# A change to a kernel

A Trainium2 kernel in Tile for eight cores. Each change is traced through the code before it is run; then its result is given, and at the end why.

## The inputs

From the reference program:

~~~python
D_MODEL = 2048
BATCH = 1
SEQ = 256
DEPTH = 1
HEAD_DIM = 128
ATTN_WIDTH = D_MODEL // 2
N_ATTN_HEADS = ATTN_WIDTH // HEAD_DIM
CONV_WIDTH = D_MODEL - ATTN_WIDTH
CONV_K = 3
IN_WIDTH = 3 * ATTN_WIDTH + 3 * CONV_WIDTH
D_FF = ((8 * D_MODEL // 3 + 255) // 256) * 256
N_MOD = 9
Q_BLOCK = 128
FFN_RES = 0.5
EPS = 1e-6
kernel_name = "hymba_stickbreak_shortconv_macaron_adaln"
_drawn_inputs = setup_float32
def setup_float32(seed: int = 0) -> dict:
    key = jax.random.key(0)
    ks = jax.random.split(key, 13)
    f32 = jnp.float32
    def nrm(k, shape, scale):
        return jax.random.normal(k, shape, f32) * scale
    return {
        "x": nrm(ks[0], (BATCH, SEQ, D_MODEL), 1.0),
        "c": nrm(ks[1], (BATCH, D_MODEL), 1.0),
        "w_ada": nrm(ks[2], (DEPTH, D_MODEL, N_MOD * D_MODEL), 0.5 * D_MODEL ** -0.5),
        "b_ada": nrm(ks[3], (DEPTH, N_MOD * D_MODEL), 0.02),
        "w1_gu": nrm(ks[4], (DEPTH, D_MODEL, 2 * D_FF), D_MODEL ** -0.5),
        "w1_down": nrm(ks[5], (DEPTH, D_FF, D_MODEL), D_FF ** -0.5),
        "w_in": nrm(ks[6], (DEPTH, D_MODEL, IN_WIDTH), D_MODEL ** -0.5),
        "q_norm_w": 1.0 + nrm(ks[7], (DEPTH, HEAD_DIM), 0.02),
        "k_norm_w": 1.0 + nrm(ks[8], (DEPTH, HEAD_DIM), 0.02),
        "conv_w": nrm(ks[9], (DEPTH, CONV_K, CONV_WIDTH), CONV_K ** -0.5),
        "w_out": nrm(ks[10], (DEPTH, D_MODEL, D_MODEL), D_MODEL ** -0.5),
        "w2_gu": nrm(ks[11], (DEPTH, D_MODEL, 2 * D_FF), D_MODEL ** -0.5),
        "w2_down": nrm(ks[12], (DEPTH, D_FF, D_MODEL), D_FF ** -0.5),
    }
def setup_float32(seed=0):
    import zlib
    import numpy as np
    out = dict(_drawn_inputs(seed))
    spreads = {}
    factors = {'q_norm_w': 28.813, 'k_norm_w': 25.244}
    for name, (base, spread) in spreads.items():
        noise = np.random.default_rng([zlib.crc32(name.encode()), seed]).standard_normal(out[name].shape)
        drawn = base * np.exp(spread * noise) if base else spread * noise
        out[name] = __import__('jax').numpy.asarray(drawn.astype(out[name].dtype))
    for name, factor in factors.items():
        out[name] = (out[name] * factor).astype(out[name].dtype)
    return out
def setup_inputs():
    return {k: jnp.asarray(v).astype(jnp.bfloat16) for k, v in setup_float32(0).items()}
~~~

## The kernel

This version passes the check below.

~~~python
from concourse import mybir, bass
from concourse.libnrt import PhysicalAddress, get_dma_mask_from_physical, logical_to_physical_core_id
from concourse.kernels.custom_comms.operand import DstId, remote_transfer
BF = mybir.dt.bfloat16
F32 = mybir.dt.float32
ACT = mybir.ActivationFunctionType
ALU = mybir.AluOpType
ET = mybir.EngineType
EPS = 1e-6
D = 2048
FF = 704
QUEUE = 800000
def input_shard_spec():
    ax = ("core_a", "core_b", "hbm")
    return {"w1_down": (None, ax, None), "w2_down": (None, ax, None), "w_in": (None, None, "core_a")}
def kernel(tc, ins, outs):
    nc = tc.nc
    out = outs[0]
    pid = None
    issued = []
    def sync(a, b):
        tc.add_manual_dep(a.ins, b.ins.name, mybir.DependencyInfo(mybir.DependencyClass.Sync, mybir.DependencyReason.DATA), reason="order")
    def dma(out, in_, after=None):
        i = nc.sync.dma_start(out=out, in_=in_)
        if after is not None:
            sync(i, after)
        size = max(out.nbytes(), 1 << 15)
        ahead = 0
        for j, n in reversed(issued):
            ahead += n
            if ahead > QUEUE:
                sync(i, j)
                break
        issued.append((i, size))
        return i
    v, s, g, pe = nc.vector, nc.scalar, nc.gpsimd, nc.tensor
    with tc.sbuf_pool(name="sb", bufs=1) as sb, tc.psum_pool(name="pp", bufs=8) as pp:
        def ps(cols=512, dt=F32):
            return pp.tile([128, cols], dt, name="ps", tag="ps")
        def T(shape, dt, name, **kw):
            return sb.tile(shape, dt, name=name, **kw)
        r_ss = [T([128, 8, 2], F32, "r_ss0")]
        r_md = T([128, 8, 4], F32, "r_md")
        bufU = [T([128, 2048], BF, f"bufU{h}") for h in range(2)]
        bufP = [T([128, 2048], BF, f"bufP{h}") for h in range(2)]
        bufH = [T([128, 2080], BF, f"bufH{h}") for h in range(2)]
        view = lambda b, f: b[:, 0:8 * f].rearrange("p (r f) -> p r f", r=8)
        r_fin = [view(bufU[i], 256) for i in range(2)]
        r_a1 = [view(bufP[h], 256) for h in range(2)]
        r_a2 = r_a1
        r_mx = r_a1
        r_h2 = [view(bufH[h], 260 - 2 * h) for h in range(2)]
        r_h3 = [view(bufH[h], 258 + 2 * h) for h in range(2)]
        r_ss = [r[:] for r in r_ss]
        recvs = r_ss + [r_md[:]] + [b[:] for b in bufU + bufP + bufH]
        w_gu = T([128, 16, 2, FF], BF, "w_gu")
        w_mx = T([128, 16, 128], BF, "w_mx")
        w_dn = T([128, 6, D], BF, "w_dn")
        xf = T([128, 16, 768], BF, "xf", tag="w_in")[:].rearrange("p a b -> p (a b)")[:, 0:2 * D].rearrange("p (h n) -> p h n", h=2)
        w_out = T([128, 16, 256], BF, "w_out")
        ada = {}
        ORDER = [1, 0, 2, 4, 3, 5, 7, 6, 8]
        brow = T([128, 256], BF, "brow")
        xin = T([128, 2, 256], BF, "xin")
        cin = T([128, 16], BF, "cin")
        cw = T([128, 2, 3], BF, "cw")
        sel = T([128, 8], F32, "sel")
        isat = T([128, 1], F32, "isat")
        qkw = T([128, 2], BF, "qkw")
        def load_ada(k):
            m = ORDER[k]
            ada[k] = T([128, 16, 256], BF, f"ada{k}", tag=f"ada{k % 3}")
            for a in range(4):
                dma(out=ada[k][:, 4 * a:4 * a + 4, :], in_=ins["w_ada"][0].rearrange("(p k) n -> p k n", k=16)[:, 4 * a:4 * a + 4, bass.ds(pid * 256 + D * m, 256)])
        def load_gu(w, pairs=range(8), after=None, small=()):
            gv = w.rearrange("(k p) n -> p k n", p=128)
            todo = list(small)
            for q in pairs:
                for hf in range(2):
                    dma(out=w_gu[:, 2 * q:2 * q + 2, hf, :], in_=gv[:, 2 * q:2 * q + 2, bass.ds(pid * FF + 5632 * hf, FF)], after=after if (q, hf) == (0, 1) else None)
                    if todo:
                        todo.pop(0)()
        def load_x(q):
            dma(out=xf[:, :, 512 * q:512 * q + 512], in_=ins["x"][0].rearrange("(h p) n -> p h n", p=128)[:, :, 512 * q:512 * q + 512])
        def mix_gu():
            for q in range(2):
                for hf in range(2):
                    v.tensor_copy(w_mx[:, 8 * q:8 * q + 8, 64 * hf:64 * hf + 64], w_gu[:, 8 * q:8 * q + 8, hf, 640:704])
        def load_dn(w, c0=0):
            for c in range(c0, 5):
                for e in range(2):
                    dma(out=w_dn[:, c, 1024 * e:1024 * e + 1024], in_=w[128 * c:128 * c + 128, 1024 * e:1024 * e + 1024])
            dma(out=w_dn[64:128, 5, :], in_=w[640:704, :])
        def load_cw(a):
            dma(out=cw[:, a, :], in_=ins["conv_w"][0].rearrange("k n -> n k")[bass.ds((pid & 3) * 256 + 128 * a, 128), :])
        small = [
            lambda: load_x(1),
            lambda: None,
            lambda: None,
            lambda: load_x(2),
            lambda: load_cw(0),
            lambda: load_x(3),
            lambda: load_cw(1),
            lambda: dma(out=qkw[:, 0:1], in_=ins["q_norm_w"].rearrange("o n -> n o")),
            lambda: dma(out=qkw[:, 1:2], in_=ins["k_norm_w"].rearrange("o n -> n o")),
            lambda: dma(out=isat[:], in_=sel[:, bass.ds(pid, 1)]),
        ]
        v.memset(brow[:], 0.0)
        v.memset(sel[:, 0:4], 1.0)
        v.memset(sel[:, 4:8], 0.0)
        v.memset(w_dn[0:64, 5, :], 0.0)
        s.dma_start(out=xf[:, :, 0:512], in_=ins["x"][0].rearrange("(h p) n -> p h n", p=128)[:, :, 0:512])
        s.dma_start(out=cin[:], in_=ins["c"][0].rearrange("(p k) -> p k", k=16))
        pid = nc.sync.partition_id()
        dma(out=xin[:], in_=ins["x"][0].rearrange("(h p) n -> p h n", p=128)[:, :, bass.ds(pid * 256, 256)])
        load_ada(0)
        dma(out=brow[0:9, :], in_=ins["b_ada"][0].rearrange("(m n) -> m n", m=9)[:, bass.ds(pid * 256, 256)])
        load_ada(1)
        def load_in(w_in):
            inv = ins["w_in"][0].rearrange("(k p) n -> p k n", p=128)
            for ty in range(3):
                for a in range(4):
                    dma(out=w_in[:, 4 * a:4 * a + 4, 256 * ty:256 * ty + 256], in_=inv[:, 4 * a:4 * a + 4, bass.ds((pid & 3) * 256 + 1024 * ty, 256)])
        def load_out():
            for a in range(4):
                dma(out=w_out[:, 4 * a:4 * a + 4, :], in_=ins["w_out"][0].rearrange("(k p) n -> p k n", p=128)[:, 4 * a:4 * a + 4, bass.ds(pid * 256, 256)])
        ident = T([128, 128], BF, "ident")
        identF = T([128, 128], F32, "identF")
        oneD = T([128, 128], BF, "oneD")
        onesF = T([128, 128], F32, "onesF")
        ones1 = T([128, 1], BF, "ones1")
        nhalf = T([128, 4], F32, "nhalf")
        maskM = T([128, 128], BF, "maskM")
        zer = T([128, 257], F32, "zer")
        s.preload_act_table(ACT.Silu)
        g.memset(identF[:], 0.0)
        g.affine_select(out=identF[:], in_=identF[:], compare_op=ALU.not_equal, fill=1.0, base=0, pattern=[[-1, 128]], channel_multiplier=1)
        g.memset(maskM[:], 0.0)
        g.affine_select(out=maskM[:], in_=maskM[:], compare_op=ALU.is_gt, fill=-1e30, base=0, pattern=[[-1, 128]], channel_multiplier=1)
        v.tensor_copy(ident[:], identF[:])
        v.memset(onesF[:], 1.0)
        v.memset(ones1[:], 1.0)
        v.memset(oneD[:], 1.0 / 128)
        v.memset(nhalf[:], -0.5)
        v.memset(zer[:], 0.0)
        v.memset(zer[:, 0:1], 1.0)
        with tc.collective(replica_groups=[list(range(8))], shared_outs=recvs, sems=24) as cc:
            semi = [0]
            def bcast(dst, src, a2a=False):
                sem = cc.sems[semi[0]]
                semi[0] += 1
                kw = dict(rearrange="R p S f -> S p R f") if a2a else dict(repeat="R p f -> S p R f")
                n = cc.remote_dma_broadcast_einops(dst, src[:], remote_sem=sem, **kw)
                return lambda: cc.wait_inc(sem, n, acquire=[dst])
            def to0(dsts, srcs):
                sems = cc.sems[semi[0]:semi[0] + len(srcs)]
                semi[0] += len(srcs)
                for arm in tc.SwitchCoreId([ET.Pool]):
                    rank = arm.logical % 8
                    p0 = logical_to_physical_core_id(arm.logical - rank, arm.node_id_4, trn_type="TRN2")
                    free = get_dma_mask_from_physical(int(arm) % 128, p0)
                    mask = sum(1 << e for e in [e for e in range(16) if free >> e & 1][:8])
                    pa = PhysicalAddress.from_phys(p0)
                    for dst, src, sem in zip(dsts, srcs, sems):
                        cc.remote_dma_fused([remote_transfer(dst_ids=[DstId(rid=pa.rid, pnc=pa.pnc)], dma_engine_mask=mask, remote_sem=sem.sem, src=src[:], dst=dst[:, rank, :])])
                    if rank == 0:
                        for dst, sem in zip(dsts, sems):
                            cc.wait_inc(sem, 64, acquire=[dst])
            with tc.manual_schedule(engines={ET.PE, ET.SP, ET.Activation, ET.DVE, ET.Pool}):
                body(nc, tc, ins, out, locals())
def body(nc, tc, ins, out, L):
    v, s, g, pe = nc.vector, nc.scalar, nc.gpsimd, nc.tensor
    T, ps, bcast, to0 = L["T"], L["ps"], L["bcast"], L["to0"]
    ident, identF, oneD, onesF, ones1, nhalf, maskM, zer = (L[k] for k in ("ident", "identF", "oneD", "onesF", "ones1", "nhalf", "maskM", "zer"))
    w_gu, w_mx, w_dn, xf, w_out, ada, ORDER, brow = (L[k] for k in ("w_gu", "w_mx", "w_dn", "xf", "w_out", "ada", "ORDER", "brow"))
    xin, cin, cw, qkw, isat = (L[k] for k in ("xin", "cin", "cw", "qkw", "isat"))
    r_ss, r_md, r_a1, r_h2, r_mx, r_h3, r_a2, r_fin = (L[k] for k in ("r_ss", "r_md", "r_a1", "r_h2", "r_mx", "r_h3", "r_a2", "r_fin"))
    mm = pe.matmul
    load_ada, load_in, load_out, load_gu, load_dn, small, bufU, sync = (L[k] for k in ("load_ada", "load_in", "load_out", "load_gu", "load_dn", "small", "bufU", "sync"))
    mix_gu = L["mix_gu"]
    cact = T([128, 16], BF, "cact")
    s.activation(cact[:], cin[:], ACT.Silu)
    def warm(n):
        p = ps()
        for _ in range(n):
            mm(p[:], lhsT=oneD[:], rhs=oneD[:].unsqueeze(1).to_broadcast([128, 4, 128]), start=True, stop=True)
    mod = {}
    def mods(k, t=None):
        m = ORDER[k]
        p = ps(2)
        for kk in range(16):
            for i in range(2):
                mm(p[:, i:i + 1], lhsT=ada[k][:, kk, 128 * i:128 * i + 128], rhs=cact[:, kk:kk + 1], start=(kk == 0 and i == 0), stop=False, skip_group_check=True)
        for i in range(2):
            last = mm(p[:, i:i + 1], lhsT=brow[:, 128 * i:128 * i + 128], rhs=ident[:, m:m + 1], start=False, stop=True, skip_group_check=True)
        if t is None:
            t = mod[m] = T([128, 2], F32, f"mod{m}")[:]
        if m in (1, 4, 7):
            v.tensor_scalar(t, p[:], 1.0, None, ALU.add)
        elif m in (2, 8):
            v.tensor_scalar(t, p[:], 0.5, None, ALU.mult)
        else:
            v.tensor_copy(t, p[:])
        return last
    X0 = T([128, 2, 256], F32, "X0", tag="Xa")
    X1 = T([128, 2, 256], F32, "X1")
    pt = ps(512, BF)
    for i in range(2):
        for h in range(2):
            pe.transpose(pt[:, 256 * i + 128 * h:256 * i + 128 * h + 128], xin[:, h, 128 * i:128 * i + 128], ident[:])
    v.tensor_copy(X0[:].rearrange("p i t -> p (i t)"), pt[:])
    def ssq_sq(k, X, halves):
        t0, t1 = 128 * halves[0], 128 * halves[-1] + 128
        sq = T([128, 2, t1 - t0], BF, f"sq{k}", tag="sq", bufs=1)
        s.activation(sq[:], X[:, :, t0:t1], ACT.Square, scale=D ** -0.5)
        return sq
    def ssq_mm(sq, dst, split=False):
        n = sq.shape[-1] // 128
        p = ps(2)
        for a in range(n):
            for i in range(2):
                mm(p[:, a:a + 1], lhsT=sq[:, i, 128 * a:128 * a + 128], rhs=ones1[:], start=(i == 0), stop=(i == 1))
        if split:
            v.tensor_scalar(dst[:, 0:1], p[:, 0:1], EPS / 8, None, ALU.add)
            v.scalar_tensor_tensor(dst[:, 1:2], p[:, 0:1], EPS / 8, dst[:, 0:1], ALU.add, ALU.subtract)
        else:
            v.tensor_scalar(dst, p[:, 0:n], EPS / 8, None, ALU.add)
    nr = {}
    def red(k, src, split=True):
        n = 1 if split else src.shape[-1]
        ms = T([128, n], F32, f"ms{k}")
        if split:
            v.tensor_reduce(ms[:], src, mybir.AxisListType.XY, ALU.add)
        else:
            v.tensor_reduce(ms[:], src.rearrange("p r n -> p n r"), mybir.AxisListType.X, ALU.add)
        r = T([128, n], F32, f"r{k}")
        g.tensor_tensor(r[:], ms[:], nhalf[:, 0:n], ALU.pow)
        nr[k] = r
    def rdg(k):
        r = nr[k]
        dg = [T([128, 128], F32, f"dg{k}_{a}", tag=f"dg{a}") for a in range(r.shape[-1])]
        for a, t in enumerate(dg):
            v.tensor_scalar(t[:], identF[:], r[:, a:a + 1], None, ALU.mult)
        nr[k] = dg
    def rmm(k, copy=True):
        p = ps(256)
        for a, t in enumerate(nr[k]):
            mm(p[:, 128 * a:128 * a + 128], lhsT=onesF[:], rhs=t[:], start=True, stop=True)
        if not copy:
            return p
        rs = T([128, 128], F32, f"rs{k}", tag=f"rs{(k - 1) % 2}")
        s.activation(rs[:], p[:, 0:128], ACT.Copy)
        return rs
    def hred(k, src):
        red(k, src[:, :, -2:])
    hs = {}
    def hs1(k, h, X, sc, n):
        hb = T([128, 2 * n + 2], BF, f"hb{k}", tag=f"hb{h}")
        hv = hb[:, 0:2 * n].rearrange("p (i t) -> p i t", i=2)
        x = X[:, :, 128 * h:128 * h + 128]
        sq = ssq_sq(k, X, [h])
        s.activation(hv[:, 0, 0:128], x[:, 0, :], ACT.Copy, scale=sc[:, 0:1])
        v.tensor_scalar(hv[:, 1, 0:128], x[:, 1, :], sc[:, 1:2], None, ALU.mult)
        hs[k] = hb, hv, sq, n
    def hs_sh(k, sh):
        v.tensor_copy(hs[k][1][:, :, 128:129], sh.rearrange("p (i o) -> p i o", o=1))
    def hs2(k, dst):
        hb, hv, sq, n = hs[k]
        ssq_mm(sq, hb[:, 2 * n:2 * n + 2], True)
    def hs3(k, dst):
        return bcast(dst, hs[k][0])
    def hk(buf, n, kc):
        return buf[:, kc // 2, n * (kc % 2):n * (kc % 2) + n]
    ss0 = T([128, 2], F32, "ss0")
    ssq_mm(ssq_sq(0, X0, [0, 1]), ss0[:])
    w = bcast(r_ss[0], ss0)
    md = T([128, 4], F32, "md")
    mods(0, md[:, 0:2])
    w()
    red(0, r_ss[0], False)
    R = nr[0]
    def xn(q):
        for h in range(2):
            a = xf[:, h, 512 * q:512 * q + 512]
            if q and h:
                s.activation(a, a, ACT.Copy, scale=R[:, h:h + 1])
            else:
                v.tensor_scalar(a, a, R[:, h:h + 1], None, ALU.mult)
    px = [None] * 4
    def xt(q):
        px[q] = [ps(512, BF) for _ in range(2)]
        for a in range(4):
            for h in range(2):
                o = 256 * (a // 2) + 128 * h
                pe.transpose(px[q][a % 2][:, o:o + 128], xf[:, h, 512 * q + 128 * a:512 * q + 128 * a + 128], ident[:])
    def h1(kc):
        return bufU[kc // 8][:, 256 * (kc % 8):256 * (kc % 8) + 256]
    def xh(q):
        for a in range(4):
            kc = 4 * q + a
            sc, sh = r_md[:, kc // 2, kc % 2:kc % 2 + 1], r_md[:, kc // 2, 2 + kc % 2:3 + kc % 2]
            p = px[q][a % 2][:, 256 * (a // 2):256 * (a // 2) + 256]
            if a % 2:
                s.activation(h1(kc), p, ACT.Identity, scale=sc, bias=sh)
            else:
                v.tensor_scalar(h1(kc), p, sc, sh, ALU.mult, ALU.add)
    xn(0)
    warm(4)
    xt(0)
    gate = mods(1, md[:, 2:4])
    w = bcast(r_md[:], md)
    load_gu(ins["w1_gu"][0], after=gate, small=small)
    load_dn(ins["w1_down"][0])
    load_ada(2)
    load_ada(3)
    load_ada(4)
    warm(2)
    w()
    pg = [ps() for _ in range(5)]
    xh(0)
    for q in range(8):
        if q in (1, 3, 5):
            xn((q + 1) // 2)
            xt((q + 1) // 2)
            xh((q + 1) // 2)
        for hf in range(2):
            for kc in (2 * q, 2 * q + 1):
                for c in range(5):
                    mm(pg[c][:, 256 * hf:256 * hf + 256], lhsT=w_gu[:, kc, hf, 128 * c:128 * c + 128], rhs=h1(kc),
                       start=(kc == 0 and hf == 0), stop=(kc == 15), skip_group_check=True)
    w_in = T([128, 16, 768], BF, "w_in", tag="w_in")
    load_in(w_in)
    pg.append(ps())
    mix_gu()
    for kc in range(16):
        mm(pg[5][:, 0:256], lhsT=w_mx[:, kc, :], rhs=h1(kc), start=(kc == 0), stop=(kc == 15))
    act = T([128, 6, 256], BF, "act")
    v.memset(act[0:64, 5, :], 0.0)
    def glu(gp, up, dst, lo=0, src_lo=None):
        n = dst.shape[-1]
        sg = T([128, 256], F32, "sg", tag="sg", bufs=2)
        s.activation(sg[lo:128, 0:n], gp, ACT.Silu)
        v.tensor_tensor(dst, sg[lo:128, 0:n], up, ALU.mult)
    for c in range(5):
        glu(pg[c][:, 0:256], pg[c][:, 256:512], act[:, c, :])
    glu(pg[5][0:64, 0:256], pg[5][64:128, 0:256], act[64:128, 5, :], lo=64)
    dsrc = [T([128, 8, 256], BF, f"dsrc{h}") for h in range(2)]
    pq = {}
    def down_q(h, q, blocks=(0, 1, 2, 3)):
        if 0 in blocks:
            pq[h, q] = ps()
        p = pq[h, q]
        for b in blocks:
            kc = 4 * q + b
            for c in range(6):
                mm(p[:, 128 * b:128 * b + 128], lhsT=w_dn[:, c, 128 * kc:128 * kc + 128], rhs=act[:, c, 128 * h:128 * h + 128], start=(c == 0), stop=(c == 5))
        if 3 not in blocks:
            return
        o = dsrc[h][:, 2 * q:2 * q + 2, :].rearrange("p s f -> p (s f)")
        if q % 2:
            s.activation(o, p[:], ACT.Copy)
        else:
            v.tensor_copy(o, p[:])
    def sum8(recv, wait):
        wait()
        p = ps(recv.shape[-1])
        for r in range(8):
            mm(p[:], lhsT=ident[:], rhs=recv[:, r, :], start=(r == 0), stop=(r == 7))
        return p
    def resid(X, p, gain, Xp, h):
        for i in range(2):
            v.scalar_tensor_tensor(X[:, i, 128 * h:128 * h + 128], p[:, 128 * i:128 * i + 128], gain[:, i:i + 1], Xp[:, i, 128 * h:128 * h + 128], ALU.mult, ALU.add)
    s.preload_act_table(ACT.Sigmoid)
    h2w, ssw = [None, None], [None, None]
    def mid(h, w):
        p = sum8(r_a1[h], w)
        resid(X1, p, mod[2], X0, h)
    def mid1(p, h, i):
        v.scalar_tensor_tensor(X1[:, i, 128 * h:128 * h + 128], p[:, 128 * i:128 * i + 128], mod[2][:, i:i + 1], X0[:, i, 128 * h:128 * h + 128], ALU.mult, ALU.add)
    cvg = T([128, 1], F32, "cvg")
    g.tensor_scalar(cvg[:], isat[:], -1.0, 1.0, ALU.mult, ALU.add)
    cwf = T([128, 2, 3], F32, "cwf")
    g.tensor_scalar(cwf[:], cw[:], cvg[:], None, ALU.mult)
    qkf = T([128, 1], F32, "qkf")
    g.tensor_tensor(qkf[:], qkw[:, 0:1], qkw[:, 1:2], ALU.mult)
    g.tensor_scalar(qkf[:], qkf[:], 128 ** -0.5, -1.0, ALU.mult, ALU.add)
    g.tensor_scalar(qkf[:], qkf[:], isat[:], 1.0, ALU.mult, ALU.add)
    cu = T([128, 2, 258], BF, "cu")
    g.memset(cu[:, :, 0:2], 0.0)
    cdiag = T([128, 3, 2, 128], BF, "cdiag")
    for k in range(3):
        for a in range(2):
            v.tensor_scalar(cdiag[:, k, a, :], ident[:], cwf[:, a, k:k + 1], None, ALU.mult)
    kT = T([128, 2, 256], BF, "kT")
    vS = T([128, 2, 256], BF, "vS")
    p_ = T([128, 2, 258], F32, "p_")
    P = T([128, 2, 258], F32, "P")
    shw = T([128, 3, 2], F32, "shw")
    shq = T([128, 2], F32, "shq")
    st = [dict(), dict()]
    def proj(h, slot, blocks=(0, 1)):
        if slot == 0 and 0 in blocks:
            h2w[h]()
        n = 129 - h
        if 0 in blocks:
            st[h][slot] = ps()
        p = st[h][slot]
        for kc in range(16):
            for a in blocks:
                mm(p[:, n * a:n * a + n], lhsT=w_in[:, kc, 256 * slot + 128 * a:256 * slot + 128 * a + 128], rhs=hk(r_h2[h], n, kc),
                   start=(kc == 0 and a == 0), stop=(kc == 15), skip_group_check=True)
    def ev(h, slot, split=False):
        d = st[h]
        n = 129 - h
        pv = d[slot][:, 0:2 * n].rearrange("p (a t) -> p a t", a=2)
        if h == 0:
            v.tensor_copy(shw[:, slot, :].rearrange("p (a o) -> p a o", o=1), pv[:, :, 128:129])
            if slot == 0:
                v.tensor_scalar(shq[:], shw[:, 0, :], qkf[:], None, ALU.mult)
        t = T([128, 2, 128], F32, f"t{h}{slot}", tag=f"t{slot}")
        d["t"] = t
        v.tensor_tensor(t[:], pv[:, :, 0:128], d["R"][:].unsqueeze(1).to_broadcast([128, 2, 128]), ALU.mult)
        if slot == 0:
            qT = T([128, 2, 128], BF, f"qT{h}")
            sq = T([128, 2, 128], BF, f"sqq{h}", tag="sqq")
            for a in range(2):
                s.activation(sq[:, a, :], t[:, a, :], ACT.Square, bias=shw[:, 0, a:a + 1])
            for a in range(2):
                s.activation(qT[:, a, :], t[:, a, :], ACT.Identity, scale=qkf[:], bias=shq[:, a:a + 1])
            d.update(qT=qT, sqq=sq)
        elif slot == 1:
            sq = T([128, 2, 128], BF, f"sqk{h}", tag="sqk")
            for a in range(2):
                s.activation(sq[:, a, :], t[:, a, :], ACT.Square, bias=shw[:, 1, a:a + 1])
            d.update(sqk=sq)
            if not split:
                ev1b(h)
    def ev1a(h):
        ev(h, 1, True)
    def ev1b(h):
        d = st[h]
        kk = T([128, 2, 128], F32, f"kk{h}", tag="kk")
        for a in range(2):
            v.tensor_scalar(kk[:, a, :], d["t"][:, a, :], shw[:, 1, a:a + 1], None, ALU.add)
        d.update(kk=kk)
    def ev2a(h):
        ev(h, 2)
    def ev2b(h):
        d = st[h]
        vT = T([128, 2, 128], BF, f"vT{h}")
        for a in range(2):
            s.activation(vT[:, a, :], d["t"][:, a, :], ACT.Identity, bias=shw[:, 2, a:a + 1])
        d.update(vT=vT)
    def ev2c(h):
        d = st[h]
        vT = d["vT"]
        v.tensor_tensor(cu[:, :, 2 + 128 * h:130 + 128 * h], d["kk"][:], vT[:], ALU.mult)
    def qn1(h):
        d = st[h]
        p = ps(4)
        for e, sq in enumerate((d["sqq"], d["sqk"])):
            for a in range(2):
                mm(p[:, 2 * e + a:2 * e + a + 1], lhsT=sq[:, a, :], rhs=oneD[:, 0:1], start=True, stop=True)
        d["np"] = p
    def qn1b(h):
        d = st[h]
        p = d["np"]
        ms = T([128, 4], F32, f"msk{h}")
        v.tensor_scalar(ms[:], p[:, 0:4], EPS, None, ALU.add)
        rq = T([128, 6], F32, f"rq{h}")
        g.tensor_tensor(rq[:, 0:4], ms[:], nhalf[:, 0:4], ALU.pow)
        g.tensor_scalar(rq[:, 4:6], rq[:, 0:2], -1.0, None, ALU.mult)
        d.update(rq=rq)
    def qdg(h):
        d = st[h]
        d["dg"] = [T([128, 128], F32, f"dgk{h}{a}", tag=f"dg{a}") for a in range(2)]
        for a in range(2):
            v.tensor_scalar(d["dg"][a][:], identF[:], d["rq"][:, 2 + a:3 + a], None, ALU.mult)
    def qmm(h):
        d = st[h]
        d["qp"] = p = ps(256)
        for a in range(2):
            mm(p[:, 128 * a:128 * a + 128], lhsT=onesF[:], rhs=d["dg"][a][:], start=True, stop=True)
    def kTm(h):
        d = st[h]
        v.tensor_tensor(kT[:, :, 128 * h:128 * h + 128], d["kk"][:], d["qp"][:].rearrange("p (a t) -> p a t", a=2), ALU.mult)
    def vtr(h):
        d = st[h]
        p = ps(256, BF)
        for a in range(2):
            pe.transpose(p[:, 128 * a:128 * a + 128], d["vT"][:, a, :], ident[:])
        d["vp"] = p
    def vtc(h):
        p = st[h]["vp"]
        s.activation(vS[:, :, 128 * h:128 * h + 128], p[:].rearrange("p (a t) -> p a t", a=2), ACT.Copy)
    def zz1(h):
        d = st[h]
        N = 128 * (h + 1)
        z = ps()
        d.update(z=z)
        d.update(sg=T([128, 2, 256], F32, f"sz{h}", tag="sz"), at=T([128, 2, 256], BF, f"at{h}", tag="at"))
        g.memset(p_[:, :, N:N + 1], 0.0)
        for a in range(2):
            mm(z[:, 256 * a + N - 128:256 * a + N], lhsT=ident[:], rhs=maskM[:], start=(a == 0), stop=False, skip_group_check=True)
            mm(z[:, 256 * a:256 * a + N], lhsT=d["qT"][:, a, :], rhs=kT[:, a, 0:N], start=False, stop=True, skip_group_check=True)
    def zz2(h, a):
        d = st[h]
        N = 128 * (h + 1)
        zv = d["z"][:, 256 * a:256 * a + N]
        s.activation(p_[:, a, 0:N], zv, ACT.Sigmoid, scale=d["rq"][:, 4 + a:5 + a])
        s.activation(d["sg"][:, a, 0:N], zv, ACT.Sigmoid, scale=d["rq"][:, a:a + 1])
    def zz3(h, a):
        N = 128 * (h + 1)
        v.tensor_tensor_scan(P[:, a, 1:N + 1][:, ::-1], p_[:, a, 1:N + 1][:, ::-1], zer[:, 0:N], 0.0, ALU.mult, ALU.add)
    def zz4(h, a):
        d = st[h]
        N = 128 * (h + 1)
        v.tensor_tensor(d["at"][:, a, 0:N], d["sg"][:, a, 0:N], P[:, a, 1:N + 1], ALU.mult)
    def zz(h):
        zz1(h)
        for a in range(2):
            zz2(h, a)
            zz3(h, a)
            zz4(h, a)
    def conv(h):
        d = st[h]
        p = ps(256)
        for a in range(2):
            for k in range(3):
                mm(p[:, 128 * a:128 * a + 128], lhsT=cdiag[:, k, a, :], rhs=cu[:, a, k + 128 * h:k + 128 + 128 * h], start=(k == 0), stop=(k == 2))
        d["cp"] = p
    def convy(h):
        d = st[h]
        y = T([128, 256], F32, f"y{h}", tag="y")
        v.tensor_tensor(y[:], d["cp"][:], d["qT"][:].rearrange("p a t -> p (a t)"), ALU.mult)
        d.update(y=y)
    def aT(h):
        d = st[h]
        pa = ps(512, BF)
        for a in range(2):
            for b in range(h + 1):
                pe.transpose(pa[:, 256 * a + 128 * b:256 * a + 128 * b + 128], d["at"][:, a, 128 * b:128 * b + 128], ident[:])
        d["pa"] = pa
    def aTc(h):
        d = st[h]
        pa = d["pa"]
        t_ = T([128, 2, 256], BF, f"aT{h}", tag="aT")
        N = 128 * (h + 1)
        v.tensor_copy(t_[:, :, 0:N], pa[:].rearrange("p (a s) -> p a s", a=2)[:, :, 0:N])
        d.update(aT=t_)
    def av(h):
        d = st[h]
        po = ps(256)
        for a in range(2):
            for b in range(h + 1):
                mm(po[:, 128 * a:128 * a + 128], lhsT=vS[:, a, 128 * b:128 * b + 128], rhs=d["aT"][:, a, 128 * b:128 * b + 128], start=(b == 0), stop=(b == h))
        ob = T([128, 256], BF, f"ob{h}")
        v.scalar_tensor_tensor(ob[:], po[:], isat[:], d["y"][:], ALU.mult, ALU.add)
        d["w"] = bcast(r_mx[h], ob)
    h3w, ss3 = [None, None], [None, None]
    X2 = T([128, 2, 256], F32, "X2", tag="Xa")
    po = {}
    def outp(h):
        st[h]["w"]()
        po[h] = ps(256)
        for kc in range(16):
            for i in range(2):
                mm(po[h][:, 128 * i:128 * i + 128], lhsT=w_out[:, kc, 128 * i:128 * i + 128], rhs=r_mx[h][:, kc // 2, 128 * (kc % 2):128 * (kc % 2) + 128],
                   start=(kc == 0 and i == 0), stop=(kc == 15), skip_group_check=True)
    def x2(h, i):
        v.scalar_tensor_tensor(X2[:, i, 128 * h:128 * h + 128], po[h][:, 128 * i:128 * i + 128], mod[5][:, i:i + 1], X1[:, i, 128 * h:128 * h + 128], ALU.mult, ALU.add)
    for q in range(4):
        pq[0, q] = ps()
    def dnA(c, kc):
        mm(pq[0, kc // 4][:, 128 * (kc % 4):128 * (kc % 4) + 128], lhsT=w_dn[:, c, 128 * kc:128 * kc + 128], rhs=act[:, c, 0:128],
           start=(c == 0 and kc % 4 == 0), stop=(c == 5), skip_group_check=True)
    for c in range(4):
        for kc in range(16):
            dnA(c, kc)
    for q in range(4):
        for c in (4, 5):
            for kc in range(4 * q, 4 * q + 4):
                dnA(c, kc)
        o = dsrc[0][:, 2 * q:2 * q + 2, :].rearrange("p s f -> p (s f)")
        if q % 2:
            s.activation(o, pq[0, q][:], ACT.Copy)
        else:
            v.tensor_copy(o, pq[0, q][:])
    wA = bcast(r_a1[0], dsrc[0], a2a=True)
    mods(2)
    load_ada(5)
    down_q(1, 0)
    down_q(1, 1)
    mods(3)
    load_ada(6)
    mid(0, wA)
    hs1(1, 0, X1, mod[4], 129)
    down_q(1, 2, (0, 1))
    mods(4)
    load_out()
    load_gu(ins["w2_gu"][0], range(2))
    load_ada(7)
    load_gu(ins["w2_gu"][0], range(2, 8))
    hs2(1, r_h2[0])
    hs_sh(1, mod[3])
    h2w[0] = hs3(1, r_h2[0])
    down_q(1, 2, (2, 3))
    down_q(1, 3)
    wB = bcast(r_a1[1], dsrc[1], a2a=True)
    warm(3)
    proj(0, 0, (0,))
    hred(1, r_h2[0])
    rdg(1)
    st[0]["R"] = rmm(1)
    proj(0, 0, (1,))
    ev(0, 0)
    pB = sum8(r_a1[1], wB)
    mid1(pB, 1, 0)
    mid1(pB, 1, 1)
    hs1(2, 1, X1, mod[4], 128)
    warm(2)
    proj(0, 1)
    ev1a(0)
    hs2(2, r_h2[1])
    h2w[1] = hs3(2, r_h2[1])
    ev1b(0)
    qn1(0)
    qn1b(0)
    proj(0, 2)
    qdg(0)
    qmm(0)
    kTm(0)
    ev2a(0)
    zz1(0)
    zz2(0, 0)
    zz2(0, 1)
    proj(1, 0)
    zz3(0, 0)
    zz4(0, 0)
    zz3(0, 1)
    zz4(0, 1)
    ev2b(0)
    hred(2, r_h2[1])
    aT(0)
    ev2c(0)
    vtr(0)
    aTc(0)
    vtc(0)
    rdg(2)
    conv(0)
    convy(0)
    st[1]["R"] = rmm(2)
    av(0)
    ev(1, 0)
    proj(1, 1)
    ev(1, 1)
    warm(2)
    mods(5)
    load_ada(8)
    load_dn(ins["w2_down"][0])
    qn1(1)
    qn1b(1)
    warm(1)
    mods(6)
    qdg(1)
    outp(0)
    qmm(1)
    x2(0, 0)
    x2(0, 1)
    hs1(3, 0, X2, mod[7], 128)
    kTm(1)
    proj(1, 2, (0,))
    hs2(3, r_h3[0])
    h3w[0] = hs3(3, r_h3[0])
    zz1(1)
    zz2(1, 0)
    zz2(1, 1)
    proj(1, 2, (1,))
    zz3(1, 0)
    zz4(1, 0)
    ev2a(1)
    ev2b(1)
    zz3(1, 1)
    zz4(1, 1)
    ev2c(1)
    warm(3)
    act2 = act
    shg = T([128, 11], F32, "shg")
    late = T([128, 6144], F32, "late", tag="w_in")
    bufP1 = L["bufP"][1]
    G3 = late[:, 3072:3328]
    gs = T([128, 2, 256], BF, "gs")
    ones = T([128, 128], BF, "ones")
    v.memset(ones[:], 1.0)
    cactF = T([128, 16], F32, "cactF")
    v.tensor_copy(cactF[:], cact[:])
    pgs = [None, None]
    rs3 = [None, None]
    def blk(h, j):
        n, per = 128 + h, 4 - h
        return pgs[h][j // per], n * (j % per)
    def up2(h, kc):
        n = 128 + h
        if kc == 0:
            h3w[h]()
            pgs[h] = [ps() for _ in range(3 + h)]
        for j in range(10):
            p, o = blk(h, j)
            mm(p[:, o:o + n], lhsT=w_gu[:, kc, j % 2, 128 * (j // 2):128 * (j // 2) + 128], rhs=hk(r_h3[h], n, kc),
               start=(kc == 0 and o == 0), stop=(kc == 15), skip_group_check=True)
    def up2_mix(h):
        n = 128 + h
        p, o = blk(h, 10)
        for kc in range(16):
            mm(p[:, o:o + n], lhsT=w_mx[:, kc, :], rhs=hk(r_h3[h], n, kc), start=(kc == 0 and o == 0), stop=(kc == 15), skip_group_check=True)
    def shift2(qs):
        for q in qs:
            m = min(3, 11 - 3 * q)
            pv = pgs[1][q][:, 0:129 * m].rearrange("p (j t) -> p j t", t=129)
            v.tensor_copy(shg[:, 3 * q:3 * q + m].rearrange("p (j o) -> p j o", o=1), pv[:, :, 128:129])
    def glu2a(h, q):
        n, per = 128 + h, 4 - h
        tt = late[:, 1536 * h:1536 * h + 1408].rearrange("p (j t) -> p j t", t=128)
        m = min(per, 11 - per * q)
        pv = pgs[h][q][:, 0:n * m].rearrange("p (j t) -> p j t", t=n)
        v.tensor_tensor(tt[:, per * q:per * q + m, :], pv[:, :, 0:128], rs3[h][:].unsqueeze(1).to_broadcast([128, m, 128]), ALU.mult)
    def glu2b(h, c):
        tt = late[:, 1536 * h:1536 * h + 1408].rearrange("p (j t) -> p j t", t=128)
        jg, ju = (2 * c, 2 * c + 1) if c < 5 else (10, 10)
        lo = 0 if c < 5 else 64
        hi = 128 if c < 5 else 64
        sg = T([128, 256], F32, "sg", tag="sg", bufs=2)
        s.activation(sg[lo:128, 0:128], tt[0:hi, jg, :], ACT.Silu, bias=shg[0:hi, jg:jg + 1])
        v.scalar_tensor_tensor(act2[lo:128, c, 128 * h:128 * h + 128], tt[lo:128, ju, :], shg[lo:128, ju:ju + 1], sg[lo:128, 0:128], ALU.add, ALU.mult)
    LAG = 10
    for k in range(16 + LAG):
        if k < 16:
            up2(0, k)
        if k == 0:
            vtr(1)
            vtc(1)
            aT(1)
            aTc(1)
            conv(1)
            convy(1)
        if k == 1:
            av(1)
            s.preload_act_table(ACT.Silu)
            hred(3, r_h3[0])
            rdg(3)
        if k == 3:
            rs3[0] = rmm(3)
        if k == 2:
            mods(7)
        if k == 4:
            outp(1)
            x2(1, 0)
            x2(1, 1)
            hs1(4, 1, X2, mod[7], 129)
            hs_sh(4, mod[6])
        if k == 6:
            hs2(4, r_h3[1])
            h3w[1] = hs3(4, r_h3[1])
        if k >= LAG:
            up2(1, k - LAG)
        if k == LAG:
            hred(4, r_h3[1])
            rdg(4)
        if k == LAG + 1:
            rs3[1] = rmm(4)
        if k == 9:
            X2t = late[:, 4096:4608].rearrange("p (h f) -> p h f", h=2)
            px = ps()
            for h in range(2):
                for i in range(2):
                    o = 256 * h + 128 * i
                    mm(px[:, o:o + 128], lhsT=X2[:, i, 128 * h:128 * h + 128], rhs=identF[:], start=True, stop=True)
            s.activation(X2t.rearrange("p h f -> p (h f)"), px[:], ACT.Copy)
        if k == 12:
            acc = late[:, 4608:4864]
            mix_gu()
            ac2 = late[:, 4864:5120]
            v.tensor_scalar(acc, brow[:], identF[:, 8:9], None, ALU.mult)
            v.tensor_scalar(ac2, ada[8][:, 0, :], cactF[:, 0:1], None, ALU.mult)
            for kk in range(1, 16):
                a = acc if kk % 2 else ac2
                v.scalar_tensor_tensor(a, ada[8][:, kk, :], cactF[:, kk:kk + 1], a, ALU.mult, ALU.add)
            v.tensor_tensor(acc, acc, ac2, ALU.add)
            v.tensor_copy(gs[:, 0, :], acc)
            v.tensor_tensor(gs[:, 1, :], acc, gs[:, 0, :], ALU.subtract)
        if k == 15:
            up2_mix(0)
            for q in range(3):
                glu2a(0, q)
    up2_mix(1)
    shift2(range(3))
    for c in range(4):
        glu2b(0, c)
    shift2([3])
    for c in range(4, 6):
        glu2b(0, c)
    for q in range(4):
        glu2a(1, q)
    for c in range(6):
        glu2b(1, c)
    dw = []
    pd = [ps() for _ in range(4)]
    for c in range(6):
        for n in range(4):
            mm(pd[n][:], lhsT=act2[:, c, 0:128], rhs=w_dn[:, c, 512 * n:512 * n + 512], start=(c == 0), stop=(c == 5))
    for n in range(4):
        o = dsrc[0][:, 2 * n:2 * n + 2, :].rearrange("p s f -> p (s f)")
        if n % 2:
            s.activation(o, pd[n][:], ACT.Copy)
        else:
            v.tensor_copy(o, pd[n][:])
    dw.append(bcast(r_a2[0], dsrc[0], a2a=True))
    fo = [T([128, 256], BF, f"fo{h}") for h in range(2)]
    fw = []
    def fin(h, p, c0):
        n = p.shape[-1]
        t = late[:, 3328 + 256 * h + c0:3328 + 256 * h + c0 + n]
        v.tensor_tensor(t, p, G3[:, c0:c0 + n], ALU.mult)
        v.tensor_tensor(fo[h][:, c0:c0 + n], t, X2t[:, h, c0:c0 + n], ALU.add)
    wj = [w_dn[:, c, :].rearrange("p (s j f) -> p j s f", s=8, j=4) for c in range(6)]
    PIECES = [(0, 128), (128, 192), (192, 256)]
    cut = lambda b, k: b[:, 8 * PIECES[k][0]:8 * PIECES[k][1]].rearrange("p (s f) -> p s f", s=8)
    bv = [cut(dsrc[1][:].rearrange("p s f -> p (s f)"), k) for k in range(3)]
    rv = [cut(bufP1, k) for k in range(3)]
    wb = []
    for j in range(4):
        parts = [(0, 64)] if j < 3 else [(0, 32), (32, 64)]
        k = max(j - 1, 0)
        for f0, f1 in parts:
            p = ps(8 * (f1 - f0))
            for c in range(6):
                mm(p[:], lhsT=act2[:, c, 128:256], rhs=wj[c][:, j, :, f0:f1], start=(c == 0), stop=(c == 5))
            o = bv[k][:, :, 64 * (j == 1) + f0:64 * (j == 1) + f1]
            pv = p[:].rearrange("p (s f) -> p s f", s=8)
            if j == 3 and f0 == 0:
                v.tensor_copy(o, pv)
            else:
                s.activation(o, pv, ACT.Copy)
        if j == 0:
            pG = ps(256)
            for i in range(2):
                mm(pG[:], lhsT=ones[:], rhs=gs[:, i, :], start=(i == 0), stop=(i == 1))
            s.activation(G3, pG[:], ACT.Copy, scale=0.5)
            dw[0]()
            sA = late[:, 3840:4096]
            v.tensor_reduce(sA, r_a2[0].rearrange("p r f -> p f r"), mybir.AxisListType.X, ALU.add)
        if j >= 1:
            wb.append(bcast(rv[k], bv[k], a2a=True))
    fin(0, sA, 0)
    for k in range(3):
        fin(1, sum8(rv[k], wb[k])[:], PIECES[k][0])
    to0(r_fin, fo)
    with tc.If(L["pid"] == 0):
        for h in range(2):
            nc.sync.dma_start(out=out[0, 128 * h:128 * h + 128, :], in_=r_fin[h].rearrange("p r f -> p (r f)"))
~~~

## The check

Each version is built for the chip and then run in the instruction-level simulator with its race detector on. The run must end, and the outputs must be finite and agree with the reference within bounds. A version can fail by a data race, a semaphore race, a deadlock, NaN or inf, wrong values, a read of memory that it has not written, or a refusal by the build. The simulator fills memory that was never written with NaN and refuses most reads of bytes that still belong to an earlier tile. Tile gives a tile its slot at its first write; tiles of one tag take their slots in the order in which the code first writes them, while other ready work may be reordered; a deadlock over slots is found when the kernel is built.

## Change 1, to the kernel above

~~~diff
--- before.py
+++ after.py
@@ -67,11 +67,12 @@
         sel = T([128, 8], F32, "sel")
         isat = T([128, 1], F32, "isat")
         qkw = T([128, 2], BF, "qkw")
-        def load_ada(k):
+        def load_ada(k, parts=range(4), after=None):
             m = ORDER[k]
-            ada[k] = T([128, 16, 256], BF, f"ada{k}", tag=f"ada{k % 3}")
-            for a in range(4):
-                dma(out=ada[k][:, 4 * a:4 * a + 4, :], in_=ins["w_ada"][0].rearrange("(p k) n -> p k n", k=16)[:, 4 * a:4 * a + 4, bass.ds(pid * 256 + D * m, 256)])
+            if parts[0] == 0:
+                ada[k] = T([128, 16, 256], BF, f"ada{k}", tag=f"ada{k % 3}")
+            for a in parts:
+                dma(out=ada[k][:, 4 * a:4 * a + 4, :], in_=ins["w_ada"][0].rearrange("(p k) n -> p k n", k=16)[:, 4 * a:4 * a + 4, bass.ds(pid * 256 + D * m, 256)], after=after if a == parts[0] else None)
         def load_gu(w, pairs=range(8), after=None, small=()):
             gv = w.rearrange("(k p) n -> p k n", p=128)
             todo = list(small)
@@ -116,11 +117,11 @@
         load_ada(0)
         dma(out=brow[0:9, :], in_=ins["b_ada"][0].rearrange("(m n) -> m n", m=9)[:, bass.ds(pid * 256, 256)])
         load_ada(1)
-        def load_in(w_in):
+        def load_in(w_in, parts, after=None):
             inv = ins["w_in"][0].rearrange("(k p) n -> p k n", p=128)
-            for ty in range(3):
-                for a in range(4):
-                    dma(out=w_in[:, 4 * a:4 * a + 4, 256 * ty:256 * ty + 256], in_=inv[:, 4 * a:4 * a + 4, bass.ds((pid & 3) * 256 + 1024 * ty, 256)])
+            for j in parts:
+                ty, a = j // 4, j % 4
+                dma(out=w_in[:, 4 * a:4 * a + 4, 256 * ty:256 * ty + 256], in_=inv[:, 4 * a:4 * a + 4, bass.ds((pid & 3) * 256 + 1024 * ty, 256)], after=after if j == parts[0] else None)
         def load_out():
             for a in range(4):
                 dma(out=w_out[:, 4 * a:4 * a + 4, :], in_=ins["w_out"][0].rearrange("(k p) n -> p k n", p=128)[:, 4 * a:4 * a + 4, bass.ds(pid * 256, 256)])
@@ -222,7 +223,7 @@
                 mm(p[:, a:a + 1], lhsT=sq[:, i, 128 * a:128 * a + 128], rhs=ones1[:], start=(i == 0), stop=(i == 1))
         if split:
             v.tensor_scalar(dst[:, 0:1], p[:, 0:1], EPS / 8, None, ALU.add)
-            v.scalar_tensor_tensor(dst[:, 1:2], p[:, 0:1], EPS / 8, dst[:, 0:1], ALU.add, ALU.subtract)
+            return v.scalar_tensor_tensor(dst[:, 1:2], p[:, 0:1], EPS / 8, dst[:, 0:1], ALU.add, ALU.subtract)
         else:
             v.tensor_scalar(dst, p[:, 0:n], EPS / 8, None, ALU.add)
     nr = {}
@@ -266,7 +267,7 @@
         v.tensor_copy(hs[k][1][:, :, 128:129], sh.rearrange("p (i o) -> p i o", o=1))
     def hs2(k, dst):
         hb, hv, sq, n = hs[k]
-        ssq_mm(sq, hb[:, 2 * n:2 * n + 2], True)
+        return ssq_mm(sq, hb[:, 2 * n:2 * n + 2], True)
     def hs3(k, dst):
         return bcast(dst, hs[k][0])
     def hk(buf, n, kc):
@@ -312,9 +313,8 @@
     load_gu(ins["w1_gu"][0], after=gate, small=small)
     load_dn(ins["w1_down"][0])
     load_ada(2)
-    load_ada(3)
-    load_ada(4)
-    warm(2)
+    load_ada(3, (0, 1))
+    warm(3)
     w()
     pg = [ps() for _ in range(5)]
     xh(0)
@@ -329,7 +329,6 @@
                     mm(pg[c][:, 256 * hf:256 * hf + 256], lhsT=w_gu[:, kc, hf, 128 * c:128 * c + 128], rhs=h1(kc),
                        start=(kc == 0 and hf == 0), stop=(kc == 15), skip_group_check=True)
     w_in = T([128, 16, 768], BF, "w_in", tag="w_in")
-    load_in(w_in)
     pg.append(ps())
     mix_gu()
     for kc in range(16):
@@ -358,9 +357,8 @@
             return
         o = dsrc[h][:, 2 * q:2 * q + 2, :].rearrange("p s f -> p (s f)")
         if q % 2:
-            s.activation(o, p[:], ACT.Copy)
-        else:
-            v.tensor_copy(o, p[:])
+            return s.activation(o, p[:], ACT.Copy)
+        return v.tensor_copy(o, p[:])
     def sum8(recv, wait):
         wait()
         p = ps(recv.shape[-1])
@@ -398,14 +396,14 @@
     shw = T([128, 3, 2], F32, "shw")
     shq = T([128, 2], F32, "shq")
     st = [dict(), dict()]
-    def proj(h, slot, blocks=(0, 1)):
-        if slot == 0 and 0 in blocks:
+    def proj(h, slot, blocks=(0, 1), kcs=range(16)):
+        if slot == 0 and 0 in blocks and kcs[0] == 0:
             h2w[h]()
         n = 129 - h
-        if 0 in blocks:
+        if 0 in blocks and kcs[0] == 0:
             st[h][slot] = ps()
         p = st[h][slot]
-        for kc in range(16):
+        for kc in kcs:
             for a in blocks:
                 mm(p[:, n * a:n * a + n], lhsT=w_in[:, kc, 256 * slot + 128 * a:256 * slot + 128 * a + 128], rhs=hk(r_h2[h], n, kc),
                    start=(kc == 0 and a == 0), stop=(kc == 15), skip_group_check=True)
@@ -468,7 +466,8 @@
         ms = T([128, 4], F32, f"msk{h}")
         v.tensor_scalar(ms[:], p[:, 0:4], EPS, None, ALU.add)
         rq = T([128, 6], F32, f"rq{h}")
-        g.tensor_tensor(rq[:, 0:4], ms[:], nhalf[:, 0:4], ALU.pow)
+        g.tensor_tensor(rq[:, 2:4], ms[:, 2:4], nhalf[:, 2:4], ALU.pow)
+        g.tensor_tensor(rq[:, 0:2], ms[:, 0:2], nhalf[:, 0:2], ALU.pow)
         g.tensor_scalar(rq[:, 4:6], rq[:, 0:2], -1.0, None, ALU.mult)
         d.update(rq=rq)
     def qdg(h):
@@ -555,8 +554,9 @@
             for b in range(h + 1):
                 mm(po[:, 128 * a:128 * a + 128], lhsT=vS[:, a, 128 * b:128 * b + 128], rhs=d["aT"][:, a, 128 * b:128 * b + 128], start=(b == 0), stop=(b == h))
         ob = T([128, 256], BF, f"ob{h}")
-        v.scalar_tensor_tensor(ob[:], po[:], isat[:], d["y"][:], ALU.mult, ALU.add)
+        last = v.scalar_tensor_tensor(ob[:], po[:], isat[:], d["y"][:], ALU.mult, ALU.add)
         d["w"] = bcast(r_mx[h], ob)
+        return last
     h3w, ss3 = [None, None], [None, None]
     X2 = T([128, 2, 256], F32, "X2", tag="Xa")
     po = {}
@@ -583,107 +583,126 @@
                 dnA(c, kc)
         o = dsrc[0][:, 2 * q:2 * q + 2, :].rearrange("p s f -> p (s f)")
         if q % 2:
-            s.activation(o, pq[0, q][:], ACT.Copy)
+            last = s.activation(o, pq[0, q][:], ACT.Copy)
         else:
             v.tensor_copy(o, pq[0, q][:])
     wA = bcast(r_a1[0], dsrc[0], a2a=True)
+    load_ada(3, (2, 3), after=last)
+    load_ada(4)
+    load_in(w_in, range(3))
     mods(2)
-    load_ada(5)
     down_q(1, 0)
     down_q(1, 1)
+    mid(0, wA)
     mods(3)
-    load_ada(6)
-    mid(0, wA)
     hs1(1, 0, X1, mod[4], 129)
-    down_q(1, 2, (0, 1))
+    down_q(1, 2)
+    down_q(1, 3, (0,))
+    hs2(1, r_h2[0])
     mods(4)
-    load_out()
-    load_gu(ins["w2_gu"][0], range(2))
-    load_ada(7)
-    load_gu(ins["w2_gu"][0], range(2, 8))
-    hs2(1, r_h2[0])
     hs_sh(1, mod[3])
     h2w[0] = hs3(1, r_h2[0])
-    down_q(1, 2, (2, 3))
-    down_q(1, 3)
+    last = down_q(1, 3, (1, 2, 3))
     wB = bcast(r_a1[1], dsrc[1], a2a=True)
-    warm(3)
-    proj(0, 0, (0,))
+    load_in(w_in, range(3, 8), after=last)
+    warm(2)
+    proj(0, 0, kcs=range(12))
     hred(1, r_h2[0])
     rdg(1)
-    st[0]["R"] = rmm(1)
-    proj(0, 0, (1,))
-    ev(0, 0)
     pB = sum8(r_a1[1], wB)
     mid1(pB, 1, 0)
     mid1(pB, 1, 1)
+    st[0]["R"] = rmm(1)
     hs1(2, 1, X1, mod[4], 128)
+    proj(0, 0, kcs=range(12, 16))
+    last = hs2(2, r_h2[1])
+    h2w[1] = hs3(2, r_h2[1])
+    load_in(w_in, range(8, 12), after=last)
+    load_out()
+    load_ada(5)
+    ev(0, 0)
     warm(2)
     proj(0, 1)
+    hred(2, r_h2[1])
     ev1a(0)
-    hs2(2, r_h2[1])
-    h2w[1] = hs3(2, r_h2[1])
     ev1b(0)
+    rdg(2)
+    proj(1, 0, (0,))
     qn1(0)
     qn1b(0)
-    proj(0, 2)
+    st[1]["R"] = rmm(2)
+    proj(1, 0, (1,))
+    ev(1, 0)
+    proj(1, 1, (0,))
     qdg(0)
     qmm(0)
     kTm(0)
-    ev2a(0)
+    proj(0, 2, (0,))
     zz1(0)
     zz2(0, 0)
     zz2(0, 1)
-    proj(1, 0)
+    proj(0, 2, (1,))
     zz3(0, 0)
     zz4(0, 0)
+    ev2a(0)
+    ev2b(0)
     zz3(0, 1)
     zz4(0, 1)
-    ev2b(0)
-    hred(2, r_h2[1])
+    proj(1, 1, (1,))
+    ev2c(0)
     aT(0)
-    ev2c(0)
     vtr(0)
     aTc(0)
     vtc(0)
-    rdg(2)
+    ev1a(1)
+    proj(1, 2, (0,))
     conv(0)
     convy(0)
-    st[1]["R"] = rmm(2)
-    av(0)
-    ev(1, 0)
-    proj(1, 1)
-    ev(1, 1)
-    warm(2)
+    last = av(0)
+    load_ada(6, after=last)
+    load_gu(ins["w2_gu"][0], range(1))
+    load_ada(7)
+    load_gu(ins["w2_gu"][0], range(1, 8))
+    ev1b(1)
+    qn1(1)
+    qn1b(1)
+    proj(1, 2, (1,))
     mods(5)
     load_ada(8)
     load_dn(ins["w2_down"][0])
-    qn1(1)
-    qn1b(1)
-    warm(1)
-    mods(6)
     qdg(1)
-    outp(0)
     qmm(1)
-    x2(0, 0)
-    x2(0, 1)
-    hs1(3, 0, X2, mod[7], 128)
     kTm(1)
-    proj(1, 2, (0,))
-    hs2(3, r_h3[0])
-    h3w[0] = hs3(3, r_h3[0])
+    ev2a(1)
+    ev2b(1)
+    ev2c(1)
     zz1(1)
     zz2(1, 0)
     zz2(1, 1)
-    proj(1, 2, (1,))
+    vtr(1)
+    vtc(1)
+    outp(0)
     zz3(1, 0)
     zz4(1, 0)
-    ev2a(1)
-    ev2b(1)
     zz3(1, 1)
     zz4(1, 1)
-    ev2c(1)
-    warm(3)
+    x2(0, 0)
+    x2(0, 1)
+    aT(1)
+    aTc(1)
+    conv(1)
+    convy(1)
+    av(1)
+    mods(6)
+    hs1(3, 0, X2, mod[7], 128)
+    warm(2)
+    hs2(3, r_h3[0])
+    h3w[0] = hs3(3, r_h3[0])
+    warm(2)
+    outp(1)
+    x2(1, 0)
+    x2(1, 1)
+    hs1(4, 1, X2, mod[7], 129)
     act2 = act
     shg = T([128, 11], F32, "shg")
     late = T([128, 6144], F32, "late", tag="w_in")
@@ -732,35 +751,20 @@
         sg = T([128, 256], F32, "sg", tag="sg", bufs=2)
         s.activation(sg[lo:128, 0:128], tt[0:hi, jg, :], ACT.Silu, bias=shg[0:hi, jg:jg + 1])
         v.scalar_tensor_tensor(act2[lo:128, c, 128 * h:128 * h + 128], tt[lo:128, ju, :], shg[lo:128, ju:ju + 1], sg[lo:128, 0:128], ALU.add, ALU.mult)
-    LAG = 10
+    LAG = 4
     for k in range(16 + LAG):
         if k < 16:
             up2(0, k)
-        if k == 0:
-            vtr(1)
-            vtc(1)
-            aT(1)
-            aTc(1)
-            conv(1)
-            convy(1)
         if k == 1:
-            av(1)
             s.preload_act_table(ACT.Silu)
             hred(3, r_h3[0])
             rdg(3)
-        if k == 3:
-            rs3[0] = rmm(3)
-        if k == 2:
             mods(7)
-        if k == 4:
-            outp(1)
-            x2(1, 0)
-            x2(1, 1)
-            hs1(4, 1, X2, mod[7], 129)
             hs_sh(4, mod[6])
-        if k == 6:
             hs2(4, r_h3[1])
             h3w[1] = hs3(4, r_h3[1])
+        if k == 2:
+            rs3[0] = rmm(3)
         if k >= LAG:
             up2(1, k - LAG)
         if k == LAG:
@@ -776,7 +780,7 @@
                     o = 256 * h + 128 * i
                     mm(px[:, o:o + 128], lhsT=X2[:, i, 128 * h:128 * h + 128], rhs=identF[:], start=True, stop=True)
             s.activation(X2t.rearrange("p h f -> p (h f)"), px[:], ACT.Copy)
-        if k == 12:
+        if k == 15:
             acc = late[:, 4608:4864]
             mix_gu()
             ac2 = late[:, 4864:5120]
~~~

### Trace

1. The hunks in order.
 - `load_ada(k, parts, after)` and `load_in(w_in, parts, after)`: the same DMAs cut into parts, with an optional wait; tags `ada0..2`, tile `w_in`.
 - `ssq_mm`, `hs2`, `down_q`, `av`: return an instruction.
 - Early section: `load_ada(3, (0, 1))`, `warm(3)`; `load_ada(4)` and `load_in` leave it.
 - `proj` gains `kcs`.
 - `qn1b`: one pow becomes two, on columns 2:4 and 0:2 of `rq`.
 - Middle section: reorders loads, `mods`, `proj`, `hred`, `rdg`, `rmm`, `ev`, `zz`, `av`, `outp`, `hs1..3`; PSUM tag `ps`, tags `dg`, `t`, `hb`, `sq`, and buffers `bufH`, `bufP`.
 - Loop: `LAG = 4`; the half-1 attention work leaves it; `acc`/`mix_gu` move from k = 12 to k = 15.

2. Do the partial loads cover all bytes? `load_in` gets range(3), range(3, 8), range(8, 12): j = 0..11, all twelve blocks. `proj(0, 0, kcs=range(12))` reads ty 0, a = 0..2, that is j = 0, 1, 2; `kcs=range(12, 16)` needs j = 3. `proj(0, 1)` needs j = 4..7 and `proj(0, 2, ...)` j = 8..11. Each is written earlier in the text. `ada[3]` is created with parts (0, 1) and completed by (2, 3) before `mods(3)`. Closed.

3. Can an `ada` slot be taken too early, or never be freed? ada3 follows ada0 (`mods(0)`), ada4 follows ada1 (`mods(1)`), ada5 follows ada2 (`mods(2)`), ada6 follows ada3, ada7 follows ada4, ada8 follows ada5. Every `mods` of the older tile stands before the new load: `load_ada(6, after=last)` follows `mods(3)`, `load_ada(7)` follows `mods(4)`, `load_ada(8)` follows `mods(5)`. No wait points forward.

4. Can the new `after=` waits form a cycle on the SP queue? The first `last` is the `s.activation` of q = 3, fed by `w_dn` loads already issued. The second is `down_q(1, 3, (1, 2, 3))`: q is odd and 3 is in blocks, so an instruction comes back. The third is the DVE op returned by `hs2(2, ...)`, and the fourth is `av(0)`'s last op, which needs w_in blocks 0..11, already issued. No cycle.

5. Accumulation in the split `proj`. `proj(0, 0, kcs=range(12))` takes the bank, starts at kc = 0, a = 0 and stops nowhere; kc = 12..15 continues with `kcs[0]` = 12, so there is no second bank and no second wait. For `proj(1, 0, (0,))` then `(1,)`, the second pass has start False throughout; its columns were cleared by the first pass's start, since the Trainium skill (PSUM) gives a zero region of the whole 2 KiB bank. They are overwritten first and then accumulate. Closed.

6. Eight PSUM slots. In the middle, `proj(1, 1, (0,))`, `proj(0, 2, (0,))` and z are open together with at most one short tile: four. In the loop, `pgs[0]` has 3 and `pgs[1]` has 4 from k = 4; `rmm(4)` at k = 5 is the eighth and is copied out at once; `px` at k = 9 is the eighth again. `mods(7)` and `hs2(4)` run at k = 1, before `pgs[1]`. It fits.

7. Single-slot tags. `dg0`: `rdg(2)` follows `rmm(1)`; `qdg(0)` follows `rmm(2)`. `sqq`: `ev(1, 0)` follows `qn1(0)`. `t1` and `sqk`: `ev1a(1)` follows `ev1b(0)` and `qn1(0)`. `kk`: `ev1b(1)` follows `kTm(0)` and `ev2c(0)`. `sq`: `hs1(4)` follows `hs2(3)`. `at`: `zz4(1)` follows `aT(0)`. `late` is first written at k = 9, after every `proj`. All in order.

8. Who waits for each received buffer before its first read? The wait for half 0 of h2 is `h2w[0]`, called inside `proj(0, 0, kcs=range(12))`; `hred(1, r_h2[0])` comes after it. For half 1 the wait is made by `if slot == 0 and 0 in blocks and kcs[0] == 0: h2w[h]()`, so the first call with h = 1 is `proj(1, 0, (0,))`. The order is now:
 `h2w[1] = hs3(2, r_h2[1])`, `ev(0, 0)`, `warm(2)`, `proj(0, 1)`, `hred(2, r_h2[1])`, `ev1a(0)`, `ev1b(0)`, `rdg(2)`, `proj(1, 0, (0,))`.
 The read by `hred(2, ...)` stands before the only wait on that receive. Formerly `proj(1, 0)` stood before `hred(2, r_h2[1])`.

9. Does anything else order it? `hred` runs `v.tensor_reduce(ms[:], src, ...)` on DVE over `r_h2[1][:, :, -2:]`, two columns from each of eight ranks. The arrivals are announced only by `return lambda: cc.wait_inc(sem, n, acquire=[dst])`, not yet called. `proj(0, 1)` calls `h2w` for no half, since slot is 1. The earlier waits, `wB` and `h2w[0]` among them, are on other semaphores and buffers. The DVE ops between are those of `ev(0, 0)`, which depend on `proj(0, 0)` and `rmm(1)`, not on the half-1 receive. Even a dependency on the local send would not order seven other cores' writes. The Trainium skill (DMA) says that only the full completion count shows that data has landed. Nothing orders the read.

10. What does the read meet? `bufH[1]` serves only `r_h2[1]` and later `r_h3[1]`, so those columns have no earlier writer. The DVE reaches `hred(2)` after a few short ops, while the skill puts about 2 µs of fixed cost on a DMA, so the bytes may well be unwritten still. If the read were let through, what it finds would go through `ms`, `pow`, `rdg(2)` and `rmm(2)` into `st[1]["R"]`. With every schedule the eight remote writes and this read remain unordered. How the builder treats the send as a writer of `dst` is not printed.

11. The other receives. `hred(3)` at k = 1 follows `up2(0, 0)`, which calls `h3w[0]()`. `hred(4)` stands at k = LAG after `up2(1, 0)`, which calls `h3w[1]()`. `outp(h)` calls its own wait. `r_h3[1]` overwriting `bufH[1]` is ordered: its senders pass `outp(1)`, which needs every core's `ob1`, and that needs `proj(1, 2)`. These hold.

12. The rest. `mix_gu()` at k = 15 still precedes `up2_mix(0)` in the same trip. `acc` and `ac2` end before `gs` is read at j = 0. The two pows in `qn1b` fill `rq[:, 0:4]` before columns 4:6 and `qdg` read it. `mods(6)` precedes `hs1(3, ...)`, and `mods(7)` precedes `hs_sh(4, mod[6])`.

13. Weighing. One fault stands: `hred(2, r_h2[1])` moved ahead of `h2w[1]()`. It is certain in program order on every core. Its plain form is a read racing remote DMA writes, so a data race is forecast. A report of never-written bytes, or of NaN, from the same read is the next most likely form.

Verdict before the run: it fails with a data race (chance of passing: 4 in 100).

### Result

The version failed with a data race.

~~~text
concourse.bass_interp.WorkerRaceCondition: Worker process crashed during simulation: 1 (exit code 1), 2 (exit code 1), 3 (exit code 1), 4 (exit code 1), 5 (exit code 1), 6 (exit code 1), 7 (exit code 1), 8 (exit code 1)
Worker 1 raised bass_rust.RaceCondition: Multi-core race on bufH1_107: prior op issued by core 0, current op issued by core 0 (detected on core 0)
READ(bufH1_107) without proper synchronization with prior op WRITE(bufH1_107) that updates collective_5_88 to 2, but this READ only waited on collective_5_88 >= 0.
Prior Instruction I-1048 :  PL RemoteDMABroadcastHostgenTriggerAnt wait:S[Activation_88]>=28 out=[dt.bfloat16@bufH1_107_set:[[2080, 128], [1, 2064]]] in=[dt.bfloat16@hb2_1030_set:[[258, 128], [1, 258]]] contiguous_bytes=516 remote_sem=106 remote_sem_name=collective_5_88 local_sem_update=SyncUpdate(sync_type='semaphore', id=139, ant_name='DMAHOSTGEN2_88', update_mode='sem-add-imm', update_value=16, update_reg=None) src_stride_d=0 src_stride_i=262144 src_stride_j=0 dst_stride_s=516 dst_stride_i=262144 dst_stride_j=0 dim_i=128 dim_j=1 dst_shared=False cce=0 cce_dtype=0 replica_group_size=8 port_p [cut]
Current Instruction I-1109 : DVE TensorReduce wait:S[DMAHOSTGEN2_88]>=32 out=[dt.float32@ms2_1108_set:[[1, 128], [1, 1]]] in=[dt.bfloat16@bufH1_107_set+256:[[2080, 128], [258, 8], [1, 2]]] op=AluOpType.add axis=AxisListType.XY  update:S[DVE_88]++1 layer=timed_kernel
Prior Instruction Traceback:
File "kernel.py", line 171, in kernel
body(nc, tc, ins, out, locals())
File "kernel.py", line 619, in body
h2w[1] = hs3(2, r_h2[1])
File "kernel.py", line 272, in hs3
return bcast(dst, hs[k][0])
File "kernel.py", line 154, in bcast
n = cc.remote_dma_broadcast_einops(dst, src[:], remote_sem=sem, **kw)
~~~

## Trying a fix

Steps 8 and 9 found this. On core 0 the prior WRITE I-1048 is `h2w[1] = hs3(2, r_h2[1])` into `bufH1_107`, counted by `collective_5_88`; the current DVE READ I-1109, writing `ms2_1108`, is `hred(2, r_h2[1])`, which waited for 0 of that count. The existing announcement must precede it.

~~~diff
--- before.py
+++ after.py
@@ -624,9 +624,9 @@
     warm(2)
     proj(0, 1)
-    hred(2, r_h2[1])
     ev1a(0)
     ev1b(0)
+    proj(1, 0, (0,))
+    hred(2, r_h2[1])
     rdg(2)
-    proj(1, 0, (0,))
     qn1(0)
     qn1b(0)
~~~

`proj(1, 0, (0,))` calls `h2w[1]()` once, so the later reduce waits for the full count, and no second announcement is added. `rdg(2)` still follows `hred(2, r_h2[1])` and precedes `rmm(2)` and `qdg(0)`, so the `dg` order stands. No PSUM tile is added. The receive needs no later send of this core, so no cycle arises. The remaining risk is a second fault in the long reordering, hidden by this race; the buffer reuses recounted so far hold. Chance of passing: 88 in 100.

The patched version passed the check.

The run confirms that the reported race is gone and that no second fault appears in the check; the patched version was not run on a chip. The patch cures the fault: the reduce now stands after the receive is announced. It gives up only the place of `hred(2, r_h2[1])` ahead of `ev1a(0)` and `ev1b(0)` on DVE. Leaving `hred(2, r_h2[1])` ahead of `ev1a(0)` and moving `proj(1, 0, (0,))` up in front of it would be another place to mend.

## Why change 1 failed

`cc.wait_inc` here only declares that the semaphore will gain a count; it executes nothing and holds no engine. Of this core's accesses of the acquired buffer, only those that come after it in the code wait for that count. In the passing kernel `proj(1, 0)` preceded the reduce and so protected it. Change 1 put `hred(2, r_h2[1])` in front of the call that runs `h2w[1]()`, so the reduce waited for none of the count.

On a chip this does harm: `hred` sums columns from eight ranks, while the message shows no wait on the receive count, and the Trainium skill (DMA) says only the full count shows that data has landed. Stale statistics would then scale half 1 (not run).

The trace in hindsight. The forecast before the first run was right. Steps 8 and 9 decided it, and they hold. Step 9's doubt is settled: the reduce does wait on the local send, `DMAHOSTGEN2_88 >= 32`, and that does not cover the receive. Step 10 left open how the builder treats the send; the message now shows `bufH1` as the send's `out=`. The failing run ended at the race report, so it does not show what would have followed along the path of step 10.

To carry over. When reads of a received buffer are moved, find the call that announces that receive's count, here hidden inside `proj`, and check that it still stands in program order before the first read of that buffer.
